# A change to a kernel

A Trainium2 kernel in raw Bass. Each change is traced through the code before it is run; then its result is given, and at the end why.

## The inputs

From the reference program:

~~~python
D_MODEL = 1024
BATCH = 1
SEQ = 512
DEPTH = 1
CTX_LEN = 256
GRID_W = 64
GDN_HEADS = 4
GDN_HEAD_DIM = 128
GDN_WIDTH = GDN_HEADS * GDN_HEAD_DIM
CONV_W = 5
CHUNK = 64
ROPE_BASE = 10000.0
NA_HEADS = 8
NA_HEAD_DIM = 64
NA_WIDTH = NA_HEADS * NA_HEAD_DIM
NA_ROWS = 8
NA_COLS = 16
MIX_WIDTH = GDN_WIDTH + NA_WIDTH
IN_COLS = 4 * GDN_WIDTH + 4 * GDN_HEADS + 3 * NA_WIDTH
N_EXPERTS = 16
CAPACITY_FACTOR = 2
D_EXPERT = 1024
EPS = 1e-6
DEPTH_2 = 2
N_META = 16
D_MIX = D_MODEL
D_POOL = D_MIX // 4
D_CONV = D_MIX // 4
D_RET = D_MIX - D_POOL - D_CONV
POOL_WINDOWS = (2, 4, 8, 16)
N_POOL_GROUPS = len(POOL_WINDOWS)
POOL_GROUP = D_POOL // N_POOL_GROUPS
CONV_WIDTH = 31
RET_HEADS = 4
RET_HEAD_DIM = D_RET // RET_HEADS
D_FF = ((8 * D_MODEL // 3 + 63) // 64) * 64
D_IN = D_POOL + 2 * D_CONV + 4 * D_RET
DEEPNORM_ALPHA = (2.0 * DEPTH_2) ** 0.25
DEEPNORM_BETA = (8.0 * DEPTH_2) ** -0.25
LN_EPS = 1e-5
_drawn_inputs = setup_inputs
def setup_inputs(seed=0):
    out = dict(first_inputs(seed))
    for name, value in second_inputs(seed + 1).items():
        if name != "x":
            out[name + "_2"] = value
    return out
def setup_inputs(seed=0):
    import zlib
    import numpy as np
    out = dict(_drawn_inputs(seed))
    spreads = {}
    factors = {'b_mod': 3.33,
     'norm_ffn': 2.715,
     'a_log': 3.447,
     'gdn_norm': 3.768,
     'na_rpb': 8.0,
     'pool_scale_2': 5.206,
     'conv_db_2': 8.0,
     'conv_ln_g_2': 6.159,
     'conv_ln_b_2': 8.0,
     'ret_gn_g_2': 5.336}
    for name, (base, spread) in spreads.items():
        noise = np.random.default_rng([zlib.crc32(name.encode()), seed]).standard_normal(out[name].shape)
        drawn = base * np.exp(spread * noise) if base else spread * noise
        out[name] = __import__('jax').numpy.asarray(drawn.astype(out[name].dtype))
    for name, factor in factors.items():
        out[name] = (out[name] * factor).astype(out[name].dtype)
    return out
~~~

## The kernel

This version passes the check below. Parts that the changes do not touch are left out, as marked.

~~~python
import numpy as np
import concourse.bass as bass
from concourse import mybir
from contextlib import ExitStack
F32 = mybir.dt.float32
F32R = mybir.dt.float32r
U32 = mybir.dt.uint32
ALU = mybir.AluOpType
ACT = mybir.ActivationFunctionType
AX = mybir.AxisListType
P = 128
D = 1024
# ... lines 13 to 30 left out
L = T + NMETA
LH = L // 2
# ... lines 33 to 51 left out
def table1():
    p = np.arange(P)[:, None]
    f = np.arange(P)[None, :]
    t = {"ident": p == f, "ones": np.ones((P, P)), "le": p <= f, "ge": p >= f, "lt": p < f, "gt": p > f}
# ... lines 56 to 71 left out
def table2():
    t = {}
    t["ident"] = np.eye(P)
    t["mean_d"] = np.full((P, 32), 1.0 / D)
    t["mean_c"] = np.full((P, P), 1.0 / 256)
    t["mean_h"] = np.full((P, P), 1.0 / RD)
# ... lines 78 to 144 left out
        PS = ctx.enter_context(nc.psum_tensor("PS", [P, 8, 512], F32))
# ... lines 146 to 159 left out
def first_block(E):
    nc, A, arena, PS, slots = (E[k] for k in ("nc", "A", "arena", "PS", "slots"))
# ... lines 162 to 166 left out
    C = {k: tab[:, a:a + n] for k, (a, n) in o1.items()}
# ... lines 168 to 180 left out
    S = Map(arena, RING1 * SLOT, RING * SLOT)
# ... lines 182 to 243 left out
    def diagonal(dve, n, a, b):
# ... lines 245 to 249 left out
        nc.vector.tensor_tensor(dg[:, a:b, :], over(C["ident"], b - a), spread(rstd[:, a:b], P), ALU.mult).then_inc(dg_sb, 1)
# ... lines 251 to 256 left out
    with nc.Block("modulate") as block:
# ... lines 258 to 276 left out
        def _(act):
            act.dma_start(sel, A["sel"].rearrange("p (a n) -> p a n", a=2)).then_inc(sel_in, 16)
            act.dma_start(C["ident"], A["tab1"][:, 0:P]).then_inc(ident_in, 16)
# ... lines 280 to 361 left out
def attention(E, V):
    nc, A, arena, PS, slots = (E[k] for k in ("nc", "A", "arena", "PS", "slots"))
    sem = V["sem"]
    used, C, hT, yT, sm = E["used"], V["C"], V["hT"], V["yT"], V["sm"]
# ... lines 366 to 370 left out
    S = Map(arena, RING1 * SLOT, RING * SLOT)
# ... lines 372 to 542 left out
    with nc.Block("na_attend") as block:
# ... lines 544 to 553 left out
        def _(pe):
            for i in range(N + LAG + 1):
# ... lines 556 to 573 left out
                if 0 <= j < N:
                    for e in range(2):
# ... lines 576 to 578 left out
                        for t in range(4):
                            last = nc.tensor.transpose(turned(e)[:, t * P:(t + 1) * P], sc[:, j % SCN, e * W + t * P:e * W + (t + 1) * P], C["ident"])
# ... lines 581 to 667 left out
def delta_rule(E, V):
    nc, A, arena, PS, slots = (E[k] for k in ("nc", "A", "arena", "PS", "slots"))
    sem = PhaseSems(nc)
    used, C, hT, yT, sm = E["used"], V["C"], V["hT"], V["yT"], V["sm"]
# ... lines 672 to 675 left out
    S = Map(arena, RING1 * SLOT, RING * SLOT)
# ... lines 677 to 757 left out
    def first_inverse(pool, s):
        for d in range(2):
# ... lines 760 to 765 left out
            nc.gpsimd.tensor_tensor(b["DX"], b["DX"], over(C["ident"], HG), ALU.add).then_inc(x0_sb[d], 1)
# ... lines 767 to 788 left out
    def turn_lower(pe, s):
        for d in range(2):
            pe.wait_ge(l_sb[d], s + 1)
            for h in range(HG):
                last = nc.tensor.transpose(PS[:, dbank(d, s), h * P:(h + 1) * P], B[d]["Lm"][:, h, :], C["ident"])
# ... lines 794 to 817 left out
    def first_inverse_turned(dve, s):
# ... lines 819 to 825 left out
        for d in range(2):
            b = B[d]
            nc.vector.tensor_tensor(b["XT"], b["XT"], over(C["ident"], HG), ALU.add).then_inc(xt0_sb[d], 1)
    with nc.Block("gdn_project") as block:
# ... lines 830 to 851 left out
        def _(pe):
# ... lines 853 to 873 left out
            def transposes(kind, c):
                if kind == "T":
                    pe.wait_ge(silu_done, CHT * (cidx[c] + 1))
                for t in tiles[c]:
# ... lines 878 to 882 left out
                    for m in range(CHT):
# ... lines 884 to 887 left out
                        last = nc.tensor.transpose(PS[:, 4 + u % 4, m * P:(m + 1) * P], src, C["ident"])
# ... lines 889 to 1096 left out
    with nc.Block("delta") as block:
# ... lines 1098 to 1124 left out
        def _(pe):
            for s in range(NT):
# ... lines 1127 to 1159 left out
                for d in range(2):
# ... lines 1161 to 1165 left out
                    if latent(d, s):
                        for h in range(HG):
                            nc.tensor.matmul(PS[:, q + 1, h * P:(h + 1) * P], kT[:, h, t * P:(t + 1) * P],
                                             qT[:, h, (t - TCT) * P:(t - TCT + 1) * P], start=True, stop=True)
                            last = nc.tensor.transpose(PS[:, q + 2, h * P:(h + 1) * P], b["qv"][:, h, :], C["ident"])
# ... lines 1171 to 1203 left out
            for t in FORD:
                for h in range(HG):
                    last = nc.tensor.transpose(PS[:, FBANK[t], h * P:(h + 1) * P], o_at[t][:, h * P:(h + 1) * P], C["ident"])
# ... lines 1207 to 1299 left out
def experts(E, V):
    nc, A, arena, PS, slots = (E[k] for k in ("nc", "A", "arena", "PS", "slots"))
    sem = PhaseSems(nc)
    used, arrived, C, yT, sm = E["used"], E["arrived"], V["C"], V["yT"], V["sm"]
# ... lines 1304 to 1311 left out
    h2T = yT
    ow = yT[:, 0, :].rearrange("p (t n) -> p t n", t=TT)
    ye, hs, hid = GT1, A2, SH2
    S = Map(arena, V["ht_at"], V["ht_at"] + DK * NT * P)
    tmp = S.take(2, 512)
    sqs = S.take(D)
    S.at = V["ht_at"] + TT * NE * CAP
    affT, work, code = S.take(T), S.take(T), S.take(T)
    wr = sm[:, 400:656].rearrange("p (k n) -> p k n", k=DK)
    lgs = S.take(TT, P)
    YORD = (2, 3, 1, 0)
    ss, rstd = sm[:, 0:4], sm[:, 4:8]
    aff = sm[:, 192:256].rearrange("p (t e) -> p t e", t=TT)
    m4, codet = sm[:, 8:12], sm[:, 256:320].rearrange("p (t e) -> p t e", t=TT)
    top8 = sm[:, 320:328]
    x_in2, r_in, y_ps, x1_done, ss_done, rt, rt_sq, h2_done, lt_ps, lgs_sb = (sem(x) for x in (
        "x_in2", "r_in", "y_ps", "x1_done", "ss_done", "rt", "rt_sq", "h2_done", "lgt_ps", "lgs_sb"))
    ht_ps, ht_sb, lg_ps, lg_ready, aff_e, aff_done, aft_ps, aft_sb, code_done, ct_ps, code_zero = (
        sem(x) for x in ("ht_ps", "ht_sb", "lg_ps", "lg_ready", "aff_e", "aff_done", "aft_ps", "aft_sb", "code_done",
                         "ct_ps", "code_zero"))
    def load_expert_chunk(sp, n, s):
        sp.dma_start(slots[s], A["wts"][bass.ds(W1N + RING * n + s, 1), :, :].rearrange("a p n -> (a p) n")).then_inc(arrived[s], 16)
    with nc.Block("route") as block:
        @block.sync
        def _(sp):
            sp.dma_start(x1, A["x"].rearrange("(t p) d -> p t d", p=P)).then_inc(x_in2, 16)
            sp.dma_start(wr.rearrange("p k n -> p (k n)"), A["w_router"]).then_inc(r_in, 16)
            E["delta_sems"].clear(sp)
            for s in range(RING1, RING):
                load_expert_chunk(sp, 0, s)
            for s in range(RING1):
                sp.wait_ge(used, W1N - RING1 + 1 + s)
                load_expert_chunk(sp, 0, s)
        @block.gpsimd
        def _(pool):
            nc.gpsimd.memset(code, 0.0).then_inc(code_zero, 1)
        @block.tensor
        def _(pe):
            w = [slots[(MODR + INC + hf) % RING1].rearrange("p (k n) -> p k n", k=DK) for hf in range(OUTC)]
            def mixed(t):
                for hf in range(OUTC):
                    for k in range(0 if t >= 2 else -4, 4):
                        last = nc.tensor.matmul(PS[:, hf * 4 + t, :], yT[:, k % DK, t * P:(t + 1) * P], w[hf][:, k % DK, :],
                                                start=(k == -4), stop=(k == 3))
                    last.then_inc(y_ps, 1)
            def turned(t):
                pe.wait_ge(h2_done, YORD.index(t) + 1)
                for half in range(2):
                    for i in range(4):
                        k = half * 4 + i
                        last = nc.tensor.transpose(PS[:, 4 * half + t, i * P:(i + 1) * P], h2[:, t, k * P:(k + 1) * P], C["ident"])
                    last.then_inc(ht_ps, 1)
            def logits(t):
                pe.wait_ge(ht_sb, 2 * YORD.index(t) + 2)
                for i in range(2):
                    for q in range(4):
                        k = 2 * q + i
                        last = nc.tensor.matmul(PS[32 * q:32 * q + 32, t, 0:P], wr[:, k, :], h2T[:, k, t * P:(t + 1) * P],
                                                start=(i == 0), stop=(i == 1))
                nc.tensor.drain().then_inc(lt_ps, 1)
            def folded(t):
                pe.wait_ge(lgs_sb, YORD.index(t) + 1)
                return nc.tensor.matmul(PS[:, 6, NE * t:NE * (t + 1)], lgs[:, t, :], C["fold"], start=True, stop=True)
            mixed(2)
            mixed(3)
            mixed(1)
            turned(2)
            turned(3)
            mixed(0)
            nc.tensor.drain().then_inc(used, OUTC)
            pe.wait_ge(r_in, 16)
            logits(2)
            logits(3)
            folded(2)
            folded(3)
            turned(1)
            logits(1)
            folded(1)
            turned(0)
            logits(0)
            folded(0).then_inc(lg_ps, 1)
            pe.wait_ge(aff_done, 1)
# ... lines 1394 to 1399 stand in the diff
            last.then_inc(ct_ps, 1)
        @block.scalar
        def _(act):
            def squares(n):
                act.wait_ge(x1_done, n + 1)
                nc.scalar.activation(sqs, x1[:, YORD[n], :], ACT.Square, accum_out=ss[:, n:n + 1])
                nc.scalar.drain().then_inc(ss_done, 1)
            def deviation(n):
                act.wait_ge(rt, n + 1)
                nc.scalar.activation(rstd[:, n:n + 1], rstd[:, n:n + 1], ACT.Sqrt).then_inc(rt_sq, 1)
            def turned(n):
                t = YORD[n]
                for half in range(2):
                    act.wait_ge(ht_ps, 2 * n + half + 1)
                    nc.scalar.activation(h2T[:, half * 4:half * 4 + 4, t * P:(t + 1) * P], heads(PS[:, 4 * half + t, :]), ACT.Copy).then_inc(ht_sb, 1)
            def logits(n):
                act.wait_ge(lt_ps, n + 1)
                nc.scalar.activation(lgs[:, YORD[n], :], PS[:, YORD[n], 0:P], ACT.Copy).then_inc(lgs_sb, 1)
            for n in range(3):
                squares(n)
                deviation(n)
            turned(0)
            turned(1)
            logits(0)
            logits(1)
            squares(3)
            deviation(3)
            turned(2)
            logits(2)
            turned(3)
            logits(3)
            act.wait_ge(lg_ready, 1)
            nc.scalar.activation(aff, aff, ACT.Exp).then_inc(aff_e, 1)
        @block.vector
        def _(dve):
            def added(n):
                t = YORD[n]
                for hf in range(OUTC):
                    dve.wait_ge(y_ps, 2 * n + hf + 1)
                    x = x1[:, t, hf * 512:(hf + 1) * 512]
                    nc.vector.tensor_tensor(tmp[:, hf, :], PS[:, hf * 4 + t, :], GT1[:, hf * 512:(hf + 1) * 512], ALU.mult)
                    nc.vector.drain()
                    if n == 0 and hf == 0:
                        dve.wait_ge(x_in2, 16)
                    nc.vector.tensor_tensor(x, x, tmp[:, hf, :], ALU.add)
                nc.vector.drain().then_inc(x1_done, 1)
            def normed(n):
                t = YORD[n]
                dve.wait_ge(ss_done, n + 1)
                nc.vector.tensor_scalar(rstd[:, n:n + 1], ss[:, n:n + 1], 1.0 / D, EPS, ALU.mult, ALU.add).then_inc(rt, 1)
                dve.wait_ge(rt_sq, n + 1)
                nc.vector.reciprocal(rstd[:, n:n + 1], rstd[:, n:n + 1])
                nc.vector.drain()
                nc.vector.scalar_tensor_tensor(h2[:, t, :], x1[:, t, :], rstd[:, n:n + 1], A2, ALU.mult, ALU.mult)
                nc.vector.drain()
                nc.vector.tensor_tensor(h2[:, t, :], h2[:, t, :], SH2, ALU.add).then_inc(h2_done, 1)
            for n in range(TT):
                added(n)
                normed(n)
            dve.wait_ge(lg_ps, 1)
            lg = PS[:, 6, 0:NE * TT].rearrange("p (t e) -> p t e", t=TT)
            nc.vector.reduce_max(m4, lg, AX.X)
            nc.vector.drain()
            nc.vector.tensor_tensor(aff, lg, spread(m4, NE), ALU.subtract).then_inc(lg_ready, 1)
            dve.wait_ge(aff_e, 1)
            nc.vector.reduce_sum(m4, aff, AX.X)
            nc.vector.drain()
            nc.vector.reciprocal(m4, m4)
            nc.vector.drain()
            nc.vector.tensor_tensor(aff, aff, spread(m4, NE), ALU.mult).then_inc(aff_done, 1)
            dve.wait_ge(aft_ps, 1)
            nc.vector.tensor_copy(work[0:NE, :], PS[0:NE, 5, :])
            for r in range(CAP // 8):
                nc.vector.drain()
                nc.vector.max(top8[0:NE, :], work[0:NE, :])
                nc.vector.drain()
                nc.vector.match_replace(out=work[0:NE, :], in_to_replace=top8[0:NE, :], in_values=work[0:NE, :], imm_value=-1.0)
            nc.vector.drain()
            nc.vector.tensor_scalar(work[0:NE, :], work[0:NE, :], 0.0, None, ALU.is_lt)
            nc.vector.memset(affT[0:NE, :], 1.0)
# ... lines 1480 to 1511 left out
    with nc.Block("experts") as block:
# ... lines 1513 to 1541 left out
        def _(pe):
# ... lines 1543 to 1575 left out
            def turn_weights(i):
                pe.wait_ge(ow_sb, i + 1)
                for t in range(TT):
                    last = nc.tensor.transpose(PS[:, 2, t * P:(t + 1) * P], ow[:, t, :], C["ident"])
                last.then_inc(wt_ps, 1)
            def turn_hidden(i):
                for half in range(2):
                    pe.wait_ge(hid_sb, 4 * i + (3 + half))
                    for f in range(4):
                        c = half * 512 + f * P
                        last = nc.tensor.transpose(PS[:, 6 + half, f * P:(f + 1) * P], hid[:, c:c + P], C["ident"])
# ... lines 1587 to 1657 left out
        def _(dve):
# ... lines 1659 to 1703 left out
            def diagonal(t):
# ... lines 1705 to 1707 left out
                nc.vector.tensor_scalar(diag[:, t, :], C["ident"], rstd[:, t:t + 1], None, ALU.mult).then_inc(dg_sb, 1)
# ... lines 1709 to 1753 left out
        for _ in range(4):
# ... lines 1755 to 1757 left out
        for _ in range(2):
# ... lines 1759 to 1766 left out
def second_block(E):
    nc, A, PS, arrived = (E[k] for k in ("nc", "A", "PS", "arrived"))
# ... lines 1769 to 1774 left out
    C = {k: tab[:, a:a + n] for k, (a, n) in o2.items()}
    assert o2["ident"] == (0, P)
# ... lines 1777 to 1783 left out
    h_hi, h_lo = f32r("h_hi", h_at, DK, L), f32r("h_lo", h_at + DK * L, DK, L)
    par = B.take(NPAR)
    pr = {k: par[:, a:a + n] for k, (a, n) in PARS.items()}
    B.at = -(-B.at // 8) * 8
    g_at = B.at
    GF = GROUPS[0][1]
    g_hi, g_lo = f32r("g_hi", g_at, GF, L), f32r("g_lo", g_at + GF * L, GF, L)
    w_hi, w_lo = f32r("w_hi", RAW * SLOT, 2, HALF), f32r("w_lo", RAW * SLOT + 2 * HALF, 2, HALF)
    M = Map(low, RAW * SLOT + 4 * HALF, RING * SLOT)
    hT = M.take(DK, L)
    sqT = hT
    M2 = Map(low, M.at, M.end)
    gs = M2.take(2, L)
    QN = L // 4
    cq, dq, dsq, vq = (M2.take(QN) for _ in range(4))
    xp, win2, yp, mrs = M.take(2, 544), M.take(2, 544), M.take(2, L), M.take(L)
    M3 = Map(high, g_at, E["TOTAL"], HIGH)
    qT, kT, sg, v = M3.take(RH, L), M3.take(RH, L), M3.take(RH, L), M3.take(5, 512)
    u = M3.take(2, CW - 1 + L)
    acc, ropet, csq = (hT[:, 2 * i:2 * i + 2, :] for i in range(3))
    sT = [hT.rearrange("p a n -> p (a n)")[:, 1808 * i:1808 * (i + 1)] for i in (1, 0)]
    sq2 = [win2[:, i, 0:L] for i in range(2)]
    y_hi, y_lo = h_hi, h_lo
    def halves(ap):
        return ap.rearrange("p (a n) -> p a n", a=2)
    def bank(b, h=None):
        return PS[:, b:b + 2, 0:LH] if h is None else PS[:, b + h, 0:LH]
    def final(l, w):
        return l == NL - 1 and w == 1
    def toks(ap, fin):
        return ap[:, NMETA:] if fin else halves(ap)
    def sums(b, fin):
        return PS[:, b, :] if fin else bank(b)
    class Sig:
        def __init__(self, name, per, first=0):
            self.sem, self.per, self.first = sem(name), per, first
        def wait(self, eng, l, n):
            eng.wait_ge(self.sem, n if l is None else l * self.per + (self.first + n))
    class LnSig:
        def __init__(self, name, per, first=None):
            self.per, self.sig = per, Sig(name, 3 * per, per if first is None else first)
            self.sem = self.sig.sem
        def wait(self, eng, l, uu, n):
            self.sig.wait(eng, l, n if l is None else uu * self.per + n)
    TO_CENTRE = {True: [4, 5, 0, 1, 6, 2, 3, 7], False: [4, 0, 1, 2, 3]}
    SQUARES = [4, 5, 0, 1, 6, 2, 3, 7]
    LOV = 3
    ln_cp, ln_cs, ln_cb, ln_ep, ln_eb, ln_vp, ln_e, ln_r, ln_i, ln_b = (LnSig(x, 1) for x in (
        "ln_cp", "ln_cs", "ln_cb", "ln_ep", "ln_eb", "ln_vp", "ln_e", "ln_r", "ln_i", "ln_b"))
    ln_es = LnSig("ln_es", 2)
    ln_d = LnSig("ln_d", len(TO_CENTRE[False]), DK)
    ln_q, ln_n, ln_h, ln_f = (LnSig(x, DK) for x in ("ln_q", "ln_n", "ln_h", "ln_f"))
    ln_lv, ln_lp = LnSig("ln_lv", LOV), LnSig("ln_lp", DK - LOV)
    def summed(eng, l, uu, m):
        if l is None:
            return
        if uu == 1:
            wo_sb.wait(eng, l, m + 1)
        else:
            dn_sb.wait(eng, l, (uu // 2) * DN + DN - DK + m + 1)
    def centred(eng, l, uu, k):
        order = TO_CENTRE[l is None]
        if k in order:
            ln_d.wait(eng, l, uu, order.index(k) + 1)
        else:
            summed(eng, l, uu, k)
    def lo_ready(eng, l, uu, k):
        if k < LOV:
            ln_lv.wait(eng, l, uu, k + 1)
        else:
            ln_lp.wait(eng, l, uu, k - LOV + 1)
    def quads(b, at, x, first, last, mean="mean_d"):
        for j in range(4):
            mm = nc.tensor.matmul(PS[32 * j:32 * j + 32, b, at:at + QN], C[mean][:, 0:32], x[:, j * QN:(j + 1) * QN], start=first, stop=last)
        return mm
    def spread_quads(b, q):
        for j in range(4):
            mm = nc.tensor.matmul(PS[:, b + j // 2, j % 2 * QN:(j % 2 + 1) * QN], C["pick"][:, j * P:(j + 1) * P], q, start=True, stop=True)
        return mm
    LN_WORK = {(1, 0): [("first", 0)], (2, 0): [("first", 1)], (3, 0): [("first", 2)], (4, 0): [("first", 3)], (4, 1): [("spread", 0)],
# ... lines 1864 to 1869 stand in the diff
        sb = stat_bank(l, uu)
        for kind, k in (LN_WORK_MIX if sb == 2 else LN_WORK).get(at, ()):
            if kind == "first":
                summed(pe, l, uu, k)
                last = quads(sb, 0, res[:, k, :], k == 0, k == 3)
                if k == 3:
                    last.then_inc(ln_cp.sem, 1)
            elif kind == "spread":
                ln_cs.wait(pe, l, uu, 1)
                spread_quads(6, cq).then_inc(ln_cb.sem, 1)
            elif kind == "rest":
                centred(pe, l, uu, k)
                last = quads(sb, 256, res[:, k, :], k == 4, k == DK - 1)
                if k == DK - 1:
                    last.then_inc(ln_ep.sem, 1)
            else:
                ln_q.wait(pe, l, uu, SQUARES.index(k) + 1)
                last = quads(sb + 1, 0, sqT[:, k, :], k == SQUARES[0], k == SQUARES[-1])
                if k == SQUARES[-1]:
                    last.then_inc(ln_vp.sem, 1)
# ... lines 1890 to 1897 stand in the diff
        def scaled(k):
            nc.vector.tensor_tensor(halves(res[:, k, :]), halves(res[:, k, :]), bank(4), ALU.mult).then_inc(ln_n.sem, 1)
        def low(k):
            ln_h.wait(dve, l, uu, k + 1)
            ln_f.wait(dve, l, uu, k + 1)
            nc.vector.tensor_tensor(h_lo[:, k, :], hT[:, k, :], h_hi[:, k, :].bitcast(F32), ALU.subtract).then_inc(ln_lv.sem, 1)
        if l is None:
            ln_cb.wait(dve, l, uu, 1)
            for k in TO_CENTRE[True]:
                minus(k).then_inc(ln_d.sem, 1)
        else:
            for m in range(5):
                evacuate(m)
            nc.vector.drain()
            ln_cb.wait(dve, l, uu, 1)
            for m, after in ((5, (4,)), (6, (0, 1)), (7, (2, 3))):
                minus(m)
                for k in after:
                    minus(k).then_inc(ln_d.sem, 1)
                nc.vector.drain()
                evacuate(m)
        ln_vp.wait(dve, l, uu, 1)
        ln_es.wait(dve, l, uu, 2)
        nc.vector.scalar_tensor_tensor(vq, PS[:, stat_bank(l, uu) + 1, 0:QN], LN_EPS, dsq, ALU.add, ALU.subtract).then_inc(ln_e.sem, 1)
        ln_r.wait(dve, l, uu, 1)
        nc.vector.reciprocal(vq, vq).then_inc(ln_i.sem, 1)
        ln_eb.wait(dve, l, uu, 1)
        minus(0)
        minus(1)
        nc.vector.drain()
        ln_b.wait(dve, l, uu, 1)
        for k in range(DK):
            scaled(k)
            if k + 2 < DK:
                minus(k + 2)
                nc.vector.drain()
            if 1 <= k <= LOV and not (l == NL - 1 and uu == 2):
                low(k - 1)
    def ln_act(act, l, uu, gain, shift, next_split, second_split):
        nc.scalar.activation(dq[:, 0:1], C["ident"][:, 0:1], ACT.Sqrt)
        ln_cp.wait(act, l, uu, 1)
        sb = stat_bank(l, uu)
        nc.scalar.activation(cq, PS[:, sb, 0:QN], ACT.Copy, scale=2.0).then_inc(ln_cs.sem, 1)
        for k in SQUARES:
            if k == 5:
                next_split()
            centred(act, l, uu, k)
            nc.scalar.activation(sqT[:, k, :], res[:, k, :], ACT.Square).then_inc(ln_q.sem, 1)
        nc.scalar.drain()
        ln_ep.wait(act, l, uu, 1)
        nc.scalar.activation(dq, PS[:, sb, 256:256 + QN], ACT.Copy).then_inc(ln_es.sem, 1)
        nc.scalar.activation(dsq, PS[:, sb, 256:256 + QN], ACT.Square).then_inc(ln_es.sem, 1)
        ln_e.wait(act, l, uu, 1)
        nc.scalar.activation(vq, vq, ACT.Sqrt).then_inc(ln_r.sem, 1)
        second_split()
        for k in range(DK):
            ln_n.wait(act, l, uu, k + 1)
            if l == NL - 1 and uu == 2:
                nc.scalar.activation(hT[:, k, :], res[:, k, :], ACT.Identity, scale=gain[:, k:k + 1], bias=shift[:, k:k + 1]).then_inc(ln_f.sem, 1)
                if k >= DK - TT:
                    out_rows(act, k - (DK - TT))
                continue
            nc.scalar.activation(h_hi[:, k, :], res[:, k, :], ACT.Identity, scale=gain[:, k:k + 1], bias=shift[:, k:k + 1]).then_inc(ln_h.sem, 1)
            nc.scalar.activation(hT[:, k, :], res[:, k, :], ACT.Identity, scale=gain[:, k:k + 1], bias=shift[:, k:k + 1]).then_inc(ln_f.sem, 1)
    def ln_pool(pool, l, uu):
        if l == NL - 1 and uu == 2:
            return
        for k in range(LOV, DK):
            ln_f.wait(pool, l, uu, k + 1)
            ln_h.wait(pool, l, uu, k + 1)
            nc.gpsimd.tensor_tensor(h_lo[:, k, :], hT[:, k, :], h_hi[:, k, :].bitcast(F32), ALU.subtract).then_inc(ln_lp.sem, 1)
    def scale_res(act):
        nc.scalar.drain()
        for k in range(DK):
            nc.scalar.activation(res[:, k, :], hT[:, k, :], ACT.Copy, scale=ALPHA).then_inc(ah_sb.sem, 1)
    w_h, w_l = (Sig(x, NS) for x in ("w_h", "w_l"))
    ah_sb = Sig("ah_sb", 3 * DK)
    base = W1N // RING1 + NE
    def landed(eng, l, c):
        eng.wait_ge(arrived[c % RAW], 16 * (base + c // RAW + 1) if l is None else
                    l * (16 * LAYC // RAW) + 16 * (base + c // RAW + 1))
    def piece(i):
        j = i % NS
        c, at, n = PIECES[j]
        return c + (LAYC if i >= NS else 0), slots[c % RAW][:, at:at + n], w_hi[:, j % 2, 0:n], w_lo[:, j % 2, 0:n]
    def split_act(act, l, i):
        if l == NL - 1 and i >= NS:
            return
        c, raw, hi, _ = piece(i)
        landed(act, l, c)
        if i >= 2:
            product_done, n = last_product[i - 2]
            product_done.wait(act, l, n)
        nc.scalar.activation(hi, raw, ACT.Copy).then_inc(w_h.sem, 1)
    def split_pool(pool, l, i):
        _, raw, hi, lo = piece(i)
        w_h.wait(pool, l, i + 1)
        nc.gpsimd.tensor_tensor(lo, raw, hi.bitcast(F32), ALU.subtract).then_inc(w_l.sem, 1)
    def weights(pe, l, i):
        w_l.wait(pe, l, i + 1)
        return piece(i)[2:]
    def product(b, w, x, first, last, fin=False):
        for i, (wi, xi) in enumerate([(0, 0), (0, 1), (1, 0)]):
            if fin:
                mm = nc.tensor.matmul(PS[:, b, :], w[wi], x[xi][:, NMETA:], start=(first and i == 0), stop=(last and i == 2))
                continue
            for h in range(2):
                mm = nc.tensor.matmul(bank(b, h), w[wi], halves(x[xi])[:, h, :], start=(first and i == 0), stop=(last and i == 2))
        return mm
    def first_two(pe, l, uu, wts, fin=False):
        def each(z, wi, x, first, last):
            if fin:
                return nc.tensor.matmul(PS[:, 2 * z, :], wts[z][wi][:, k, :], x[:, NMETA:], start=first, stop=last)
            for h in range(2):
                mm = nc.tensor.matmul(bank(2 * z, h), wts[z][wi][:, k, :], halves(x)[:, h, :], start=first, stop=last)
            return mm
        for k in range(DK):
            ln_h.wait(pe, l, uu, k + 1)
# ... lines 2016 to 2021 stand in the diff
    UP = 2 * FT - 1
    up_ps, sl_sb, g_sb, gh_sb, gl_sb = Sig("up_ps", 2 * UP), *(Sig(x, 2 * FT) for x in ("sl_sb", "g_sb", "gh_sb", "gl_sb"))
    DN = DK * len(GROUPS)
    dn_ps, dn_sb = (Sig(x, 2 * DN) for x in ("dn_ps", "dn_sb"))
    def ffn_pe(pe, l, w):
        i = w * S_FFN2
        fin = final(l, w)
        for g, (f0, nf) in enumerate(GROUPS):
            d0 = w * DN + g * DK
            for f in range(f0, f0 + nf):
                nz = 2 if f < FT - 1 else 1
                wt = [x.rearrange("p (z k n) -> p z k n", z=nz, k=DK) for x in weights(pe, l, i)]
                if f == 0:
                    for last in first_two(pe, l, 2 * w - 1, [[x[:, z] for x in wt] for z in range(2)], fin):
                        last.then_inc(up_ps.sem, 1)
                for z in range(nz if f else 0):
                    if f - f0 >= 2:
                        (g_sb if z else sl_sb).wait(pe, l, w * FT + f - 1)
                    elif g:
                        dn_sb.wait(pe, l, d0 - DK + 5 + 2 * (f - f0) + z)
                    for k in range(DK):
                        last = product(4 * (f % 2) + 2 * z, [x[:, z, k, :] for x in wt], (h_hi[:, k, :], h_lo[:, k, :]), k == 0, k == DK - 1, fin)
                    last.then_inc(up_ps.sem, 1)
                i += 1
            for m in range(DK):
                if m % 2 == 0:
                    wt = [x.rearrange("p (m f n) -> p m f n", m=2, f=nf) for x in weights(pe, l, i)]
                apart = 2 if g == len(GROUPS) - 1 else 4
                if m >= apart:
                    dn_sb.wait(pe, l, d0 + m - apart + 1)
                for f in range(nf):
                    if m == 0 and f == 0:
                        sl_sb.wait(pe, l, w * FT + f0 + nf - 1)
                    if m == 0 and f in (0, nf - 2, nf - 1):
                        gl_sb.wait(pe, l, w * FT + f0 + max(f + 1, nf - 2))
                    r = slice(0, 64 if f0 + f == FT - 1 else P)
                    last = product(2 * (m % apart), [x[r, m % 2, f, :] for x in wt], (g_hi[r, f, :], g_lo[r, f, :]), f == 0, f == nf - 1, fin)
                    if g == len(GROUPS) - 1 and f in (1, nf - 2):
                        ln_pe(pe, l, 2 * w, (m, int(f > 1)))
                last.then_inc(dn_ps.sem, 1)
                if m % 2:
                    i += 1
    def ffn_act(act, l, w):
        i = w * S_FFN2
        fin = final(l, w)
        for g, (f0, nf) in enumerate(GROUPS):
            for f in range(f0, f0 + nf):
                if f:
                    split_act(act, l, i + 1)
                else:
                    scale_res(act)
                n = w * FT + f
                up_ps.wait(act, l, w * UP + 2 * f + 1)
                if f >= 2:
                    gl_sb.wait(act, l, n - 1)
                if f < FT - 1:
                    nc.scalar.activation(toks(gs[:, f % 2, :], fin), sums(4 * (f % 2), fin), ACT.Silu).then_inc(sl_sb.sem, 1)
                    r = slice(0, P)
                else:
                    nc.scalar.activation(toks(gs[64:128, f % 2, :], fin), sums(4, fin)[0:64], ACT.Silu).then_inc(sl_sb.sem, 1)
                    r = slice(0, 64)
                g_sb.wait(act, l, n + 1)
                nc.scalar.activation(toks(g_hi[r, f - f0, :], fin), toks(gs[r, f % 2, :], fin), ACT.Copy).then_inc(gh_sb.sem, 1)
                i += 1
            for _ in range(2 * DNC - (g == len(GROUPS) - 1)):
                split_act(act, l, i + 1)
                i += 1
    def ffn_pool(pool, l, w):
        for i in range(w * S_FFN2 + 2, min(w * S_FFN2 + S_MIX + 2, NS if final(l, w) else NS + 2)):
            split_pool(pool, l, i)
    def ffn_dve(dve, l, w):
        fin = final(l, w)
        for g, (f0, nf) in enumerate(GROUPS):
            for f in range(f0, f0 + nf):
                n = w * FT + f
                up_ps.wait(dve, l, w * UP + min(2 * f + 2, UP))
                sl_sb.wait(dve, l, n + 1)
                if f < FT - 1:
                    x, r = gs[:, f % 2, :], slice(0, P)
                    nc.vector.tensor_tensor(toks(x, fin), toks(x, fin), sums(4 * (f % 2) + 2, fin), ALU.mult).then_inc(g_sb.sem, 1)
# ... lines 2102 to 2128 left out
    def conv_acc(t):
        return PS[:, 4 + 2 * t:6 + 2 * t, 0:LH]
# ... lines 2131 to 2135 left out
    for _, _, e in units:
# ... lines 2137 to 2171 left out
    def mix_pe(pe, l):
        for w, (kind, t, _) in enumerate(units):
# ... lines 2174 to 2233 left out
        def values(h):
# ... lines 2235 to 2239 left out
            for hf in range(2):
                lo, hi = hf * LH, (hf + 1) * LH
                parts = [i for i, (s, n) in enumerate(TILES) if s < hi]
                for i in parts:
# ... lines 2244 to 2246 left out
                    last = nc.tensor.matmul(PS[:, 4 + hf, a - lo:LH], v[0:n, i, h * P:(h + 1) * P], sT[h % 2][0:n, c:c + hi - a],
                                            start=(i == 0), stop=(i == parts[-1]))
            last.then_inc(ro_ps.sem, 1)
        def group_mean(h):
# ... lines 2251 to 2253 left out
            for hf in range(2):
                last = nc.tensor.matmul(bank(GN_BANK[h], hf), C["mean_h"], halves(qT[:, h, :])[:, hf, :], start=True, stop=True)
            last.then_inc(gm_ps.sem, 1)
        def group_var(h):
            gq_sb.wait(pe, l, h + 1)
            quads(GN_BANK[h], 0, sq2[h % 2], True, True, "mean_h").then_inc(gv_ps.sem, 1)
# ... lines 2260 to 2312 left out
    def mix_act(act, l):
# ... lines 2314 to 2353 left out
        def head_out(h):
            ro_ps.wait(act, l, h + 1)
            nc.scalar.activation(halves(qT[:, h, :]), PS[:, 4:6, 0:LH], ACT.Copy).then_inc(ro_sb.sem, 1)
# ... lines 2357 to 2429 left out
    def mix_dve(dve, l):
# ... lines 2431 to 2452 left out
        for i in range(8):
# ... lines 2454 to 2460 left out
            nc.vector.tensor_tensor(halves(ropet[0:64, i % 2, :]), PS[64:128, b:b + 2, 0:LH], halves(C["sin"][64:128, :]), ALU.mult)
            nc.vector.tensor_tensor(halves(ropet[64:128, i % 2, :]), PS[0:64, b:b + 2, 0:LH], halves(C["sin"][0:64, :]), ALU.mult)
# ... lines 2463 to 2538 left out
    def turned(t, k, b):
        s = NMETA + t * P
        return nc.tensor.transpose(PS[:, b + t, k % 4 * P:(k % 4 + 1) * P], hT[:, k, s:s + P], C["ident"])
# ... lines 2542 to 2747 left out
~~~

## The check

Each version is built for the chip and then run in the instruction-level simulator with its race detector on. The run must end, and the outputs must be finite and agree with the reference within bounds. A version can fail by a data race, a semaphore race, a deadlock, NaN or inf, wrong values, a read of memory that it has not written, or a refusal by the build. The simulator fills memory that was never written with NaN and refuses most reads of bytes that still belong to an earlier tile.

## Change 1, to the kernel above

~~~diff
--- before.py
+++ after.py
@@ -1394,6 +1394,8 @@
             for t in range(TT):
                 last = nc.tensor.transpose(PS[0:NE, 5, t * P:(t + 1) * P], aff[:, t, :], C["ident"])
             last.then_inc(aft_ps, 1)
+            for _ in range(18):
+                nc.tensor.matmul(PS[:, 7, :], C["ident"], h2T[:, 0, :], start=True, stop=True)
             pe.wait_ge(code_done, 1)
             for t in range(TT):
                 last = nc.tensor.transpose(PS[:, 6, t * P:(t + 1) * P], code[:, t * P:(t + 1) * P], C["ident"])
@@ -1864,6 +1866,9 @@
                (6, 0): [("rest", 4), ("square", 4), ("rest", 5)], (6, 1): [("square", 5), ("square", 0)],
                (7, 0): [("rest", 6), ("square", 1)], (7, 1): [("square", 6), ("square", 2)], "end": [("square", 3), ("rest", 7), ("square", 7)]}
     LN_WORK_MIX = {**LN_WORK, (1, 0): [], (2, 0): [("first", 0)], (2, 1): [("first", 1)]}
+    def filler(n):
+        for _ in range(n):
+            nc.tensor.matmul(PS[:, 7, LH:LH + P], C["ident"], C["mean_h"], start=True, stop=True)
     def stat_bank(l, uu):
         return 2 if l is not None and uu == 1 else 4
     def ln_pe(pe, l, uu, at):
@@ -1890,8 +1895,10 @@
         if at == "end":
             ln_es.wait(pe, l, uu, 1)
             spread_quads(6, dq).then_inc(ln_eb.sem, 1)
+            filler(2)
             ln_i.wait(pe, l, uu, 1)
             spread_quads(4, vq).then_inc(ln_b.sem, 1)
+            filler(6)
     def ln_dve(dve, l, uu, evacuate):
         def minus(k):
             return nc.vector.tensor_tensor(halves(res[:, k, :]), halves(res[:, k, :]), bank(6), ALU.subtract)
@@ -2016,6 +2023,8 @@
             for z in range(2):
                 for wi in range(2):
                     each(z, wi, h_hi[:, k, :], k == 0 and wi == 0, False)
+            if k == 0:
+                filler(6)
             lo_ready(pe, l, uu, k)
             ends = [each(z, 0, h_lo[:, k, :], False, k == DK - 1) for z in range(2)]
         return ends
~~~

### Trace

1. The diff, hunk by hunk.
 - Hunk 1 (`route`, PE): 18 matmuls into `PS[:, 7, :]`, reading `C["ident"]` and `h2T[:, 0, :]`, between the `aft_ps` increment and the `code_done` wait.
 - Hunk 2: `filler(n)`, n matmuls into `PS[:, 7, LH:LH + P]` from `C["ident"]` and `C["mean_h"]`.
 - Hunk 3 (`ln_pe`, "end"): `filler(2)` after the bank 6 spread, `filler(6)` after the bank 4 spread.
 - Hunk 4 (`first_two`): `filler(6)` at k == 0, before `lo_ready`.
 - No semaphore, tag or allocation changes.

2. Hunk 1, operands. Stationary [128,128], moving [128,512], output 512 fp32, one full bank. Are all 512 columns of `h2T[:, 0, :]` written? ACT writes them per t with half 0. `logits(0)` waits `ht_sb` for 2*3+2 = 8, which is every half of every t. The read is ordered.

3. Hunk 1, bank 7. Earlier users are `mixed(3)` with hf 1 (4+3 = 7), DVE `added(1)`, `turned(3)` half 1 (4+3 = 7) and ACT's evacuation. `turned(3)` waited `h2_done` for 2, after DVE's reads. ACT's read is covered by `ht_sb` for 4 in `logits(3)`. DVE meanwhile copies bank 5. Nobody printed touches bank 7 at that point.

4. Hunk 1, alias. `ow = yT[:, 0, :]` is the same memory as `h2T[:, 0, :]`. Could `ow` be written while the fillers read? Its printed reader, `turn_weights`, is in the later `experts` block; the writer is left out. The fillers precede the transposes that raise `ct_ps`, and the Trainium skill's TensorE page says matmuls complete in program order. No printed line writes `ow` earlier.

5. Hunk 2, geometry. L = 512+16 = 528, LH = 264, so columns 264 to 391 of bank 7. `mean_h` is [128,128]. The output fits. `bank(6)` is `PS[:, 6:8, 0:LH]`: columns 0 to 263 of banks 6 and 7. Bytes are disjoint, yet bank 7 and all four quadrants are shared. Table loading is left out.

6. Hunk 3, first trip. PE: `spread_quads(6, dq).then_inc(ln_eb.sem, 1)`. For j = 2, 3 this writes bank 6 + 1 = 7. Then two fillers write bank 7, then `ln_i.wait`. DVE: reciprocal raises `ln_i`, `ln_eb.wait`, `minus(0)`, `minus(1)`, each reading `bank(6)`. Is `filler(2)` finished before `minus(0)`? `ln_eb` was raised by the spread, before the fillers, and no filler carries an increment. Nothing orders them, though timing may separate these two.

7. Hunk 3, second trip. After `ln_i` PE runs `spread_quads(4, vq).then_inc(ln_b.sem, 1)` and six fillers into bank 7. DVE after `ln_i` runs `minus(0)` and `minus(1)`, waits `ln_b`, then `scaled(0)`, `minus(2)`, a drain, and so on to `minus(7)` at k = 5. Does any wait hold PE? After `ln_i` the next PE wait is in the consumer, after `filler(6)`. Does any wait hold DVE? `ln_b` is raised before the fillers. So six PE writes to bank 7 are unordered against `minus(2)` onward.

8. Do disjoint columns excuse this? The Trainium skill's PSUM page says collisions go by bank and 32-partition quadrant, not by address: a TensorE write beside a VectorE read raises an error even on disjoint columns. Both sides span 128 partitions, so every quadrant is shared.

9. Hunk 4. `ln_h.wait` for k = 0 needs ACT after `scaled(0)`. PE writes banks 0 to 3 for h_hi, then fills bank 7 six times, while DVE still has `minus(2)` to `minus(7)` ahead or in progress. It is the same hazard. Could `start=True` damage an open sum? The `first_two` sums lie in banks 0 to 3, and `first_mm` clears only the written bank. Accumulated values stay right.

10. Does the printed code share banks elsewhere this way? Stats use `sb` and `sb + 1`, the `cq` and `dq` spreads 6 and 7, the `vq` spread 4 and 5, the last down group banks 0 to 3 with `apart` 2; each crossing near the layernorm end has a wait, such as `ln_i` before bank 4 is rewritten.

11. Weighing. Hunk 1 closes through `ht_sb` and bank separation. Deadlock is unlikely because no wait or increment moved. Values stay finite and unread columns absorb the filler output. What remains is bank 7: PE filler writes unordered with DVE `minus(k)` reads, met first in the second block's initial layernorm and repeated afterwards. The forecast is a PSUM bank conflict. The doubt left is whether the detector counts disjoint columns of one bank.

Verdict before the run: it fails with a data race (chance of passing: 30 in 100).

### Result

The version failed with a data race.

~~~text
PsumBankConflict: PSUM bank conflict (core 0): DVE READ(PS) and the earlier PE WRITE(PS) both use PSUM bank 7, partitions 0-31, and nothing orders them: the earlier instruction is PE instruction #3680 and engine DVE is only synchronized with PE instructions through #3678.
Prior Instruction I-7225 :  PE Matmult out=[dt.float32@PS_set+3848:[[4096, 128], [1, 128]]] in=[dt.float32@high_51_set+288:[[28524, 128], [1, 128]], dt.float32@high_51_set:[[28524, 128], [1, 128]]] start_tensor_calc=True stop_tensor_calc=True tile_size=(128, 128) tile_position=(0, 0) 
Current Instruction I-24976 : DVE TensorTensor wait:S[ln_eb]>=1 out=[dt.float32@high_51_set+4130:[[28524, 128], [1, 528]]] in=[dt.float32@high_51_set+4130:[[28524, 128], [1, 528]], dt.float32@PS_set+3072:[[4096, 128], [512, 2], [1, 264]]] op=AluOpType.subtract 
~~~

## Trying a fix

Step 6 found it: PE #3680, a `filler(2)` matmul at 3848 = 7*512 + 264, follows the `ln_eb` spread at #3678, while `minus(0)` reads bank 7. Steps 7 and 9 are its siblings. A repair needs a bank without readers: bank 0, filled before `first_two` opens sums there.

~~~diff
--- before.py
+++ after.py
@@ -1869,5 +1869,5 @@
     def filler(n):
         for _ in range(n):
-            nc.tensor.matmul(PS[:, 7, LH:LH + P], C["ident"], C["mean_h"], start=True, stop=True)
+            nc.tensor.matmul(PS[:, 0, LH:LH + P], C["ident"], C["mean_h"], start=True, stop=True)
     def stat_bank(l, uu):
         return 2 if l is not None and uu == 1 else 4
@@ -2021,9 +2021,9 @@
         for k in range(DK):
             ln_h.wait(pe, l, uu, k + 1)
+            if k == 0:
+                filler(6)
             for z in range(2):
                 for wi in range(2):
                     each(z, wi, h_hi[:, k, :], k == 0 and wi == 0, False)
-            if k == 0:
-                filler(6)
             lo_ready(pe, l, uu, k)
             ends = [each(z, 0, h_lo[:, k, :], False, k == DK - 1) for z in range(2)]
~~~

At "end" PE has waited for all squares and `summed` values, so the evacuations of bank 0 likely precede the fillers; `minus` and `scaled` read banks 4 to 7. In `first_two` the fillers now precede the sums, whose `start=True` comes afterwards, so no open sum loses its written bits. The risk is a left-out reader of bank 0, most likely around the mixing unit or the start of the second block. Chance of passing: 88 in 100.

The patched version passed the check.

The pass confirms that bank 0 is free of unordered accesses at these points in the simulator; the patched version was not run on a chip. The patch cures the fault, with no added wait. "A repair needs a bank without readers" is too strict: `ffn_act` reads bank 0 through `sums(4 * (f % 2), fin)`, at other times, and ordered accesses are enough. It gives up fillers between the k = 0 `h_hi` products and `lo_ready`. The forecast guessed at the left-out `evacuate` lines. Hunk 1 was not tested alone.

## Why change 1 failed

The deciding rule is on the Trainium skill's PSUM page: a TensorE write beside a VectorE read conflicts by bank and 32-partition quadrant, whatever the columns. Before the change, the increment sat on the last PE write to that bank ahead of the reads, so the wait covered every write.

On a chip (not run), overlap of the two would raise `PSUM_COLLISION` and give the reader wrong data, by the same page, so this is harm.

The trace in hindsight. The forecast was right, and by the right cause. Step 6 decided it, and its hedge that timing may separate the pair is answered by the message, which asks for an order and blames that pair. Step 8 supplied the bank and quadrant rule, and the result settles the closing doubt of step 11: disjoint columns of one bank count. The hazards of steps 7 and 9 lie after the reported stop, so no run showed them; the patched version has all its layernorm fillers in bank 0, and those of `first_two` ahead of the sums. Hunk 1's 18 matmuls stay in the patched version, which supports steps 2 to 4. Steps 4, 5 and 10 leaned partly on left-out lines.

To carry over. When dummy matmuls are added after a matmul that carries the semaphore increment, check whether any engine released by that increment accesses the same PSUM bank and quadrant, even at other columns, with nothing else to order the two. If they move to another bank, check that no open accumulation lives there in the quadrants they write, and that other engines' accesses to it are ordered against them.
